# A change to a kernel

A Trainium2 kernel in Tile. Each change is traced through the code before it is run; then its result is given, and at the end why.

## The inputs

From the reference program:

~~~python
D_MODEL = 2048
BATCH = 1
SEQ = 512
DEPTH = 1
CHUNK = 64
Q_BLOCK = 128
MIX_WIDTH = D_MODEL
DIFF_HEADS = 4
DIFF_QK_DIM = 128
DIFF_V_DIM = 2 * DIFF_QK_DIM
DIFF_WIDTH = DIFF_HEADS * DIFF_V_DIM
GMLP_CHUNK = 128
GMLP_GROUPS = 8
GMLP_GROUP_DIM = 128
GMLP_WIDTH = GMLP_GROUPS * GMLP_GROUP_DIM
IN_DIM = 3 * DIFF_HEADS * 2 * DIFF_QK_DIM // 2 * 2 // 2 * 1 + 0
IN_DIM = 2 * (DIFF_HEADS * 2 * DIFF_QK_DIM) + DIFF_WIDTH + 2 * GMLP_WIDTH
NUM_BUCKETS = 32
MAX_DISTANCE = 128
FFN_HIDDEN = ((8 * D_MODEL // 3 + 255) // 256) * 256
PLE_DIM = 256
EPS = 1e-6
NEG_INF = -1e30
kernel_name = "hybrid_diffattn_gmlp_chunk_causal_block"
_drawn_inputs = setup_inputs
def setup_inputs(seed: int = 0) -> dict:
    key = jax.random.key(seed)
    ks = jax.random.split(key, 24)
    f32 = jnp.float32
    nrm = lambda k, shape, s: jax.random.normal(k, shape, f32) * s
    gain = lambda k, shape: 1.0 + 0.05 * jax.random.normal(k, shape, f32)
    return {
        "x": jax.random.normal(ks[0], (BATCH, SEQ, D_MODEL), f32),
        "p": jax.random.normal(ks[1], (DEPTH, BATCH, SEQ, PLE_DIM), f32),
        "w_in": nrm(ks[2], (DEPTH, D_MODEL, IN_DIM), D_MODEL ** -0.5),
        "w_out": nrm(ks[3], (DEPTH, MIX_WIDTH, D_MODEL), MIX_WIDTH ** -0.5),
        "attn_norm_g": gain(ks[4], (DEPTH, D_MODEL)),
        "ffn_norm_g": gain(ks[5], (DEPTH, D_MODEL)),
        "final_norm_g": gain(ks[6], (D_MODEL,)),
        "lambda_q1": nrm(ks[7], (DEPTH, DIFF_QK_DIM), 0.1),
        "lambda_k1": nrm(ks[8], (DEPTH, DIFF_QK_DIM), 0.1),
        "lambda_q2": nrm(ks[9], (DEPTH, DIFF_QK_DIM), 0.1),
        "lambda_k2": nrm(ks[10], (DEPTH, DIFF_QK_DIM), 0.1),
        "subln_g": gain(ks[11], (DEPTH, DIFF_V_DIM)),
        "rel_bias": nrm(ks[12], (NUM_BUCKETS, DIFF_HEADS), 0.2),
        "gmlp_ln_g": gain(ks[13], (DEPTH, GMLP_WIDTH)),
        "gmlp_ln_b": nrm(ks[14], (DEPTH, GMLP_WIDTH), 0.02),
        "gmlp_ws": nrm(ks[15], (DEPTH, GMLP_GROUPS, GMLP_CHUNK, GMLP_CHUNK), GMLP_CHUNK ** -0.5),
        "gmlp_b": gain(ks[16], (DEPTH, GMLP_GROUPS, GMLP_CHUNK)),
        "ffn_w1": nrm(ks[17], (DEPTH, D_MODEL, FFN_HIDDEN), D_MODEL ** -0.5),
        "ffn_w3": nrm(ks[18], (DEPTH, D_MODEL, FFN_HIDDEN), D_MODEL ** -0.5),
        "ffn_w2": nrm(ks[19], (DEPTH, FFN_HIDDEN, D_MODEL), FFN_HIDDEN ** -0.5),
        "pl_w_up": nrm(ks[20], (DEPTH, PLE_DIM, D_MODEL), PLE_DIM ** -0.5),
        "pl_w_gate": nrm(ks[21], (DEPTH, D_MODEL, D_MODEL), D_MODEL ** -0.5),
    }
def setup_inputs(seed=0):
    import zlib
    import numpy as np
    out = dict(_drawn_inputs(seed))
    spreads = {}
    factors = {'lambda_k1': 3.912,
     'lambda_q2': 3.816,
     'gmlp_ln_g': 3.485,
     'gmlp_ln_b': 8.0,
     'gmlp_b': 3.154,
     'ffn_norm_g': 3.08,
     'subln_g': 4.478}
    for name, (base, spread) in spreads.items():
        noise = np.random.default_rng([zlib.crc32(name.encode()), seed]).standard_normal(out[name].shape)
        drawn = base * np.exp(spread * noise) if base else spread * noise
        out[name] = __import__('jax').numpy.asarray(drawn.astype(out[name].dtype))
    for name, factor in factors.items():
        out[name] = (out[name] * factor).astype(out[name].dtype)
    return out
~~~

## The kernel

This version passes the check below. Parts that the changes do not touch are left out, as marked.

~~~python
import math
from contextlib import ExitStack, nullcontext
import numpy as np
import concourse.bass as bass
import concourse.tile as tile
from concourse import mybir
from concourse.masks import make_identity
from concourse._compat import with_exitstack
F32 = mybir.dt.float32
F32R = mybir.dt.float32r
AF = mybir.ActivationFunctionType
ALU = mybir.AluOpType
AX = mybir.AxisListType
PSUM = bass.MemoryType.PSUM
DRAM = bass.MemoryType.DRAM
P = 128
D = 2048
T = 512
KT = D // P
# ... lines 20 to 23 left out
HID = 5632
HT = HID // P
EPS = 1e-6
NEG = -1e30
CK = 4
SKEW = 2
AHEAD = 4
# ... lines 31 to 36 stand in the diff
TAB = 3 * P
BIAS_W = 5 * P
EDGES = (8, 12, 16, 23, 32, 46, 64, 91)
def bucket(rel):
# ... lines 41 to 51 stand in the diff
    nc = tc.nc
    const = ctx.enter_context(tc.tile_pool(name="const", bufs=1))
    sm = ctx.enter_context(tc.tile_pool(name="sm", bufs=4))
    dr = ctx.enter_context(tc.tile_pool(name="dr", bufs=1, space=DRAM))
    pt = ctx.enter_context(tc.tile_pool(name="pt", bufs=2, space=PSUM))
    ctx.enter_context(tc.tile_pool(name="pad", side="right", bufs=1)).tile([P, 24], F32, name="pad")
    ident = const.tile([P, P], F32, name="ident")
    make_identity(nc, ident)
# ... lines 60 to 63 left out
    gain = const.tile([P, 2, KT], F32, name="gain")
# ... lines 65 to 67 left out
    side, bias = [], []
# ... lines 69 to 76 left out
    def drain_side():
        while side:
            tick()
    recent, loaded, product = [], [], []
    def behind():
        stack = ExitStack()
        for i in recent + product:
            stack.enter_context(tc.issue_after(i.ins))
        return stack
    def following(fn, *a):
        with behind():
            fn(*a)
    def split(dst, src, scale=None):
        hi, lo = dst
        if scale is None:
            recent[:] = (nc.scalar.copy(out=hi, in_=src),
                         nc.vector.tensor_tensor(out=lo, in0=src, in1=hi.bitcast(F32),
                                                 op=ALU.subtract))
        else:
            nc.scalar.activation(hi, src, AF.Copy, scale=scale)
            nc.vector.scalar_tensor_tensor(out=lo, in0=src, scalar=scale, in1=hi.bitcast(F32),
                                           op0=ALU.mult, op1=ALU.subtract)
    def pool(name, side=None, **kw):
        return tc.tile_pool(name=name, side=side, reuse_waits="tile", **kw)
    wraw = 3
    def load_w(src, n):
        raw = rp.tile([P, CK, 256], F32, name="raw", bufs=wraw)
        hi = wp.tile([P, CK, 256], F32R, name="whi", bufs=2)
        lo = wp.tile([P, CK, 256], F32R, name="wlo", bufs=2)
# ... lines 106 to 108 left out
    def gemm(w, op, evac, pg, before=None):
        nk = w.shape[1]
        ps = pg.tile([P, 2, T], F32, name="ps")
        for k0 in range(0, nk, CK):
            n = min(CK, nk - k0)
            with tc.high_priority(PRIO):
                hi, lo = load_w(w[:, k0:k0 + n], n)
            if before:
                before(k0)
            for j in range(n):
                k = k0 + j
                for m in range(2):
                    ms = slice(m * P, (m + 1) * P)
                    for i, (a, b) in enumerate(((hi, 0), (hi, 1), (lo, 0))):
                        nc.tensor.matmul(ps[:, m], lhsT=a[:, j, ms], rhs=op[k][:, b],
                                         start=k == 0 and i == 0,
                                         stop=k == nk - 1 and i == 2)
                if j % 2 or n < CK:
                    tick()
        for m in range(2):
            evac(m, ps[:, m])
    def op_tile(pool):
        return pool.tile([P, 2, T], F32R, name="op", bufs=KT)
    def seven(o):
        return lambda i, x, s: o[:, i, x, s * P:(s + 1) * P]
    def moving7(pool, bufs, tmp, src, scales):
        t = tmp.tile([P, 8, 256], F32, name="t8", bufs=1)
        for i, (u, v) in enumerate(((slice(0, 8, 7), scales[0]), (slice(5, 7), scales[1]))):
            nc.scalar.activation(t[:, u], src[:, i].rearrange("p (n q) -> p n q", n=2), AF.Copy,
                                 scale=v)
        for o, x, y, f in ((1, 7, 6, ALU.add), (2, 1, 0, ALU.subtract), (4, 0, 7, ALU.subtract),
                           (3, 5, 2, ALU.subtract)):
            nc.vector.tensor_tensor(t[:, o], t[:, x], t[:, y], op=f)
# ... lines 142 to 175 stand in the diff
            return pp.tile([P, 2, T], F32, name="c", bufs=3)
        def later(n, fn, *a):
            todo.setdefault(now + n, []).append((fn, a))
        def load(pool, src, name, bufs):
            t = pool.tile([P, 2, T], F32, name=name, bufs=bufs)
# ... lines 181 to 211 stand in the diff
            if i == 0:
                sub(held[c][0], held[c][1], x)
            elif i == 2:
                sub(held[c][1], held[c][2], held[c][1])
            elif i == 5:
                sub(held[c][0], x, held[c][0])
            return o
        acc, ready, kept = {}, {}, []
        ahead = 2
# ... lines 221 to 236 stand in the diff
                    for k, x, y in order:
# ... lines 238 to 252 stand in the diff
            def multiply(s, c, whi, wlo, p):
                for e in range(2):
# ... lines 255 to 325 stand in the diff
                return
            h = int(n == "c21")
            for s in range(2):
                nc.scalar.activation(t[:, s], (acc if h else t)[:, s], AF.Silu,
                                     scale=r[0][:, 2 * h + s:2 * h + s + 1])
# ... lines 331 to 339 stand in the diff
            self.first = True
            self.n = n
        def add(self, src, tp, bufs=2, tag="aT"):
            if self.first:
                nc.scalar.activation(self.acc, src, AF.Square)
                self.first = False
            else:
                sq = tp.tile([P, T], F32, name="sq", tag=tag, bufs=bufs)
                nc.scalar.activation(sq, src, AF.Square)
                nc.gpsimd.tensor_tensor(self.acc, self.acc, sq, op=ALU.add)
        def token(self):
            with behind():
                return self._token()
        def _token(self):
            ps = pt.tile([P, T], F32, name="pt")
            for t in range(4):
                nc.tensor.matmul(ps[:, t:t + 1], lhsT=self.acc[:, t * P:(t + 1) * P],
                                 rhs=ones[:, 0:1], start=True, stop=True)
            r = const.tile([P, 4], F32, name="rt")
            rsqrt(ps[:, 0:4], 4, self.n, r)
            return r
# ... lines 361 to 372 left out
    xop, xs, rt = [], [], []
    zqk = dr.tile([3, P, 2, T], F32, name="zqk")
    zg = dr.tile([2, 2, P, 2, T], F32, name="zg")
    with pool("osm", bufs=1) as osm:
        pcp, pap, pbp = (pool(n, side="right", bufs=1) for n in ("p0", "p1", "p2"))
        pc, pa, pb = pcp.__enter__(), pap.__enter__(), pbp.__enter__()
        pp = ctx.enter_context(ppp := ExitStack()).enter_context(
            pool("ppx", bufs=1, space=PSUM))
        rms = Rms(D, pc.tile([P, T], F32, name="acc"))
# ... lines 382 to 399 left out
            t = pa.tile([P, 4, 256], F32, name="t4")
# ... lines 401 to 408 left out
        def stationary(c, o):
            def at(i, x, s):
                if 0 < i < 5:
                    return o[:, i - 1, x, s * P:(s + 1) * P]
                n = s + (2 if i == 6 else 0)
                return xop[2 * c + (i > 0)][:, x, n * P:(n + 1) * P]
            return at
        load_x(1)
        ps = [pp.tile([P, 2, T], F32, name="c", bufs=3) for _ in range(3)]
        def load_w4(src):
            raw = pb.tile([P, CK, 256], F32, name="raw", bufs=3)
            hi = pa.tile([P, CK, 256], F32R, name="whi", bufs=2)
            lo = pa.tile([P, CK, 256], F32R, name="wlo", bufs=2)
# ... lines 422 to 436 left out
        sop = []
# ... lines 438 to 448 left out
        for k0 in range(0, KT, CK):
            hi, lo = load_w4([([(slice(0, CK), w_in[1, :, k0:k0 + CK])], slice(0, CK))])
            if k0 == 0:
                store(0, "c21")
                store(1, "c12")
            for j in range(CK):
                products(ps[2], hi, lo, j, k0 + j)
        store(2, "c21")
        pbp.__exit__(None, None, None)
        pap.__exit__(None, None, None)
        pcp.__exit__(None, None, None)
# ... lines 460 to 466 stand in the diff
            u, f = int(n[1]) - 1, int(n[2]) - 1
            for s in range(2):
                nc.scalar.activation(t[:, s], (t if acc is None else acc)[:, s],
                                     AF.Copy if g else AF.Gelu_apprx_tanh,
                                     scale=rt[0][:, 2 * u + s:2 * u + s + 1])
# ... lines 472 to 480 stand in the diff
    rp = wp = wpp.__enter__()
    pscp = pool("psc", bufs=1, space=PSUM)
    psc = pscp.__enter__()
    pgp = pool("pg", bufs=2, space=PSUM)
    pg = pgp.__enter__()
    pa = pool("pa", side="right", bufs=2)
    hp = pa.__enter__()
    def pair():
        return hp.tile([P, 2, T], F32, name="z", bufs=8)
# ... lines 490 to 521 left out
        ps = pt.tile([P, T], F32, name="pt")
        nc.tensor.matmul(ps, lhsT=ones, rhs=diag.rearrange("p t q -> p (t q)"), start=True,
                         stop=True)
        nc.scalar.copy(out=rb, in_=ps)
# ... lines 526 to 545 left out
            ps = pt.tile([P, T], F32, name="pt")
# ... lines 547 to 566 left out
    def mixed_tile():
        return hp.tile([P, T], F32, name="mixed", tag="mixed", bufs=KT)
    def scaled(dst):
        def evac(m, ps):
            nc.vector.tensor_tensor(dst[:, m], ps, rb, op=ALU.mult)
        return evac
    def attention(h, qT, kT):
# ... lines 574 to 576 left out
        for i in range(4):
# ... lines 578 to 597 left out
            at = hp.tile([P, T], F32, name="at")
# ... lines 599 to 603 left out
            ps = pt.tile([P, T], F32, name="pt")
# ... lines 605 to 609 left out
            po = pt.tile([P, T], F32, name="pt")
# ... lines 611 to 614 left out
            on = hp.tile([P, 256], F32, name="on")
# ... lines 616 to 621 left out
            ps = pt.tile([P, T], F32, name="pt")
# ... lines 623 to 644 left out
            ps = pt.tile([P, T], F32, name="pt")
# ... lines 646 to 660 left out
    held = []
# ... lines 662 to 676 left out
    for j in range(4):
        zu = pair()
        gemm(w_in[8 + j], xop, scaled(zu), pg)
        gated(j, zu)
    drain_side()
    mop = []
    for k in range(KT):
        o = op_tile(opa)
        split((o[:, 0], o[:, 1]), mixed[k])
        mop.append(o)
# ... lines 687 to 706 stand in the diff
            xr = hq.tile([P, T], F32, name="xr")
            nc.gpsimd.dma_start(out=xr, in_=xT[:, 2 * j + m])
            nc.vector.tensor_tensor(ho[:, m], ps, xr, op=ALU.add)
            if j < KP - 1:
# ... lines 711 to 860 stand in the diff
        with behind() if g and not ends else nullcontext():
            nc.scalar.activation(t, src, AF.Sigmoid)
        nc.vector.tensor_tensor(t, t, o, op=ALU.mult)
        end = nc.vector.tensor_tensor(t, t, h, op=ALU.add)
        if not ends:
            later(2 if g else 1, both, t, u, f)
            return
        if n == "c11":
            both(t, u, f)
        else:
            squares(t, u, f, half)
        with tc.issue_after(end.ins):
            for fn in waiting:
                fn()
        waiting.clear()
        scale = final(u, *([half] if half in (0, 1) else []))
        if half == 0:
            waiting.append(scale)
# ... lines 879 to 889 stand in the diff
    def squares(t, u, f, s):
        tc.keep_in_program_order(nc.scalar.activation(
            pt.tile([P, T], F32, name="pt"), t, AF.Square,
# ... lines 893 to 900 stand in the diff
        scaled_up.add((u, f))
        t = res[u, f]
        nc.vector.tensor_tensor(t, t, gains_b[0][:, f:f + 1].broadcast_to([P, 2, T]), op=ALU.mult)
    def final(u, *half):
        half = half or range(2)
        i, n = 2 * u + half[0], len(half)
        ss = sm.tile([P, 2], F32, name="fs", bufs=2)
        nc.vector.tensor_reduce(out=ss[:, :n], in_=ssq[:, i:i + n], axis=AX.X, op=ALU.add)
        r = rsqrt(ss[:, :n], n, D)
        def scale():
            for f in (0, 2, 1, 3):
                t = res[u, f]
                for e, s in enumerate(half):
                    if (u, f) in scaled_up:
                        nc.scalar.activation(t[:, s], t[:, s], AF.Copy, scale=r[:, e:e + 1])
                    else:
                        nc.vector.scalar_tensor_tensor(out=t[:, s], in0=t[:, s],
                                                       scalar=r[:, e:e + 1],
                                                       in1=gains_b[2][:, f - 2],
                                                       op0=ALU.mult, op1=ALU.mult)
# ... lines 921 to 940 stand in the diff
    return np.ascontiguousarray(a.T.reshape(-1, P, a.shape[0]).transpose(1, 0, 2))
def _weight(w):
    k, m = w.shape
    return np.ascontiguousarray(w.reshape(k // P, P, m // 256, 256).transpose(2, 1, 0, 3))
def _weight_nat(w):
    k, m = w.shape
    t = w.reshape(k // P, P, m // T, T).transpose(2, 1, 0, 3)
    return np.ascontiguousarray(t).reshape(m // T, P, k // P * 2, 256)
def _weight7(w1, w3):
# ... lines 950 to 955 stand in the diff
    a = {k: np.asarray(v) for k, v in inputs.items()}
    onehot = np.zeros((NB, TAB), np.float32)
# ... lines 958 to 964 stand in the diff
        "w_in": _weight(np.concatenate([w_in[:, :2 * GW], w_in[:, 3 * GW:4 * GW]], axis=1)),
        "w_vg": _weight7(*(np.concatenate([w_in[:, n * GW + h * T:n * GW + (h + 1) * T]
# ... lines 967 to 975 stand in the diff
        "subg": _features(a["subln_g"][0]),
        "lam_v": np.stack([a["lambda_q1"][0], a["lambda_k1"][0], a["lambda_q2"][0],
# ... lines 978 to 995 left out
~~~

## The check

Each version is built for the chip and then run in the instruction-level simulator with its race detector on. The run must end, and the outputs must be finite and agree with the reference within bounds. A version can fail by a data race, a semaphore race, a deadlock, NaN or inf, wrong values, a read of memory that it has not written, or a refusal by the build. The simulator fills memory that was never written with NaN and refuses most reads of bytes that still belong to an earlier tile. Tile gives a tile its slot at its first write; tiles of one tag take their slots in the order in which the code first writes them, while other ready work may be reordered; a deadlock over slots is found when the kernel is built. The race detector takes semaphore waits and drains, with what follows from them, as order. Queue order serves between TensorE's matmuls and transposes, except in the row-tile case below; on another engine it does not order a compute instruction's write after an earlier compute instruction's read, whatever the distance. It also counts as data races, when nothing orders them, two engines on one PSUM bank and 32-partition quadrant, reads included; two matmuls from different row tiles of one tiling mode into one bank and quadrant; and two Pool instructions in which different Q7 cores both read or both write the same 16 partitions, the cores being counted from each operand's start partition. A wait on an engine's compute instruction covers its earlier compute instructions. Most reads of SBUF or PSUM bytes last written under another tensor's name are refused, padding included.

## Change 1, to the kernel above

~~~diff
--- before.py
+++ after.py
@@ -31,6 +31,7 @@
 EARLY = 5
 RAWS = 4
 PRIO = 80
+LEAD = 4
 FIRST = 4
 XB = 12
 KP = KT // 2
@@ -41,11 +42,22 @@
     n = abs(rel)
     b = n if n < 8 else 7 + sum(n >= e for e in EDGES)
     return b + (NB // 2 if rel > 0 else 0)
-class Lazy:
-    def __init__(self, items, base):
-        self.items, self.base = items, base
-    def __getitem__(self, i):
-        return self.items[self.base + i]
+class Phase:
+    def __init__(self, w=None, groups=(), op=None, done=None, late=False, pre=None, plain=None,
+                 at=None, order=None):
+        self.order = order
+        self.w, self.groups, self.op, self.done, self.late = w, groups, op, done, late
+        self.pre, self.plain, self.at = pre, plain, at or {}
+        self.steps = [(self, -1, f, 0) for f in range(plain[1].shape[0])] if plain else []
+        self.first = []
+        for g, (_, _, kw) in enumerate(groups):
+            self.first.append(len(self.steps))
+            for lead, lag in ((0, 1), (2, 3), (4, 5), (6, None)):
+                for c in range(kw + (lag is not None)):
+                    if c < kw:
+                        self.steps.append((self, g, lead, c))
+                    if lag is not None and c:
+                        self.steps.append((self, g, lag, c - 1))
 @with_exitstack
 def block_kernel(ctx: ExitStack, tc: tile.TileContext, out, xT, pT, w_in, w_vg, w_out, w13, w2,
                  w_up, w_gate, gains, fgain, subg, lam_v, rel_bias, onehot, lng, lnb, wsT, bsp):
@@ -142,34 +154,18 @@
         o = pool.tile([P, 7, 2, 256], F32R, name="op7", bufs=bufs)
         nc.scalar.copy(out=o[:, :, 0], in_=t[:, 0:7])
         nc.vector.tensor_tensor(o[:, :, 1], t[:, 0:7], o[:, :, 0].bitcast(F32), op=ALU.subtract)
-        return seven(o)
-    def moving7_plain(pool, tmp, src):
-        a11, a21, a12, a22 = (src[:, i, n:n + 256] for i in range(2) for n in (0, 256))
-        t, v = tmp(), tmp()
-        for o, x, y, f in ((t[:, 0], a21, a22, ALU.add), (t[:, 1], t[:, 0], a11, ALU.subtract),
-                           (v[:, 0], a12, t[:, 1], ALU.subtract),
-                           (v[:, 1], a11, a21, ALU.subtract)):
-            nc.vector.tensor_tensor(o, x, y, op=f)
-        o = pool.tile([P, 7, 2, 256], F32R, name="op7", bufs=1)
-        split((o[:, 0, 0], o[:, 0, 1]), a11)
-        split((o[:, 1:3, 0], o[:, 1:3, 1]), t)
-        split((o[:, 3:5, 0], o[:, 3:5, 1]), v)
-        split((o[:, 5:7, 0], o[:, 5:7, 1]), src[:, 1].rearrange("p (n q) -> p n q", n=2))
-        return seven(o)
-    def winograd(rp, hp, bp, tp, pp, op, w, late, done, at, extra=None, nraw=3, nhalf=3):
-        ng = w.shape[0]
-        steps = []
-        if extra:
-            eop, ew, evac = extra
-            steps = [(-1, f, 0) for f in range(ew.shape[0])]
-        kw = KP // 2
-        for g in range(ng):
-            for lead, lag in ((0, 1), (2, 3), (4, 5), (6, None)):
-                for c in range(kw + (lag is not None)):
-                    if c < kw:
-                        steps.append((g, lead, c))
-                    if lag is not None and c:
-                        steps.append((g, lag, c - 1))
+        return o
+    def sums7(at, eng):
+        for o, x, y, f in ((1, 7, 6, ALU.add), (4, 0, 7, ALU.subtract), (2, 1, 0, ALU.subtract),
+                           (3, 5, 2, ALU.subtract)):
+            eng.tensor_tensor(at(o), at(x), at(y), op=f)
+    def stream(rp, hp, bp, tp, pp, phases, nraw=3, nhalf=3, kmax=KP // 2):
+        steps = [s for f in phases for s in f.steps]
+        at, n = {}, 0
+        for f in phases:
+            for k, v in f.at.items():
+                at.setdefault(n + k, []).extend(v)
+            n += len(f.steps)
         todo = {}
         now = 0
         def bank():
@@ -181,31 +177,33 @@
             with tc.high_priority(PRIO):
                 nc.sync.dma_start(out=t, in_=src)
             return t
-        def raw(g, b, c, name="raw"):
-            src = w[g, :, b, 2 * c:2 * c + 2]
-            return load(bp, src, name, kw) if b == 1 else load(rp, src, name, nraw)
+        def raw(f, g, b, c, name="raw"):
+            n, k, _ = f.groups[g]
+            c = f.order[c] if f.order else c
+            src = f.w[n, :, b, k + 2 * c:k + 2 * c + 2]
+            return load(bp, src, name, kmax) if b == 1 else load(rp, src, name, nraw)
         def sub(o, x, y):
             nc.vector.tensor_tensor(o, x, y, op=ALU.subtract)
         held = {}
-        def halves(i=0, c=0):
+        def halves(late=False, c=0):
             return tuple(
-                (bp.tile([P, 2, T], F32R, name=n, tag="b12", bufs=kw) if i == 6 and late and
-                 c >= nhalf else hp.tile([P, 2, T], F32R, name=n, bufs=nhalf)) for n in ("whi", "wlo"))
-        def prepare(g, i, c):
+                (bp.tile([P, 2, T], F32R, name=n, tag="b12", bufs=kmax) if late and c >= nhalf
+                 else hp.tile([P, 2, T], F32R, name=n, bufs=nhalf)) for n in ("whi", "wlo"))
+        def prepare(f, g, i, c):
             if g < 0:
-                x = load(rp, ew[i], "raw", nraw)
+                x = load(rp, f.plain[1][i], "raw", nraw)
             elif i == 0:
-                x = raw(g, 0, c)
-                t1 = tp.tile([P, 2, T], F32, name="t1", bufs=kw)
-                held[c] = [t1, raw(g, 1, c, "b12")]
+                x = raw(f, g, 0, c)
+                t1 = tp.tile([P, 2, T], F32, name="t1", bufs=kmax)
+                held[c] = [t1, raw(f, g, 1, c, "b12")]
             elif i == 2:
-                held[c].append(raw(g, 3, c))
+                held[c].append(raw(f, g, 3, c))
                 sub(held[c][0], held[c][2], held[c][0])
             elif i == 5:
-                x = raw(g, 2, c)
+                x = raw(f, g, 2, c)
             if g >= 0 and i not in (0, 5):
                 x = held[c][{1: 0, 2: 0, 3: 2, 4: 1, 6: 0}[i]]
-            o = halves(i if g == ng - 1 else 0, c)
+            o = halves(f.late and g == len(f.groups) - 1 and i == 6, c)
             split(o, x)
             if g < 0:
                 return o
@@ -221,16 +219,20 @@
         def prepare_step(n):
             with tc.high_priority(PRIO) if n < FIRST * ahead else nullcontext():
                 ready[n] = prepare(*steps[n])
+            if n + LEAD < len(steps) and steps[n + LEAD][0].pre:
+                f, *a = steps[n + LEAD]
+                f.pre(*a)
         for n in range(len(steps) + ahead):
             now = n - ahead
-            plain = now >= 0 and steps[now][0] < 0
+            plain = now >= 0 and steps[now][1] < 0
             if n < len(steps) and not plain:
                 prepare_step(n)
             if now < 0:
                 continue
-            g, i, c = steps[now]
+            f, g, i, c = steps[now]
             if plain:
-                kept = ready.pop(now)
+                eop, _, evac = f.plain
+                halfs = ready.pop(now)
                 for s in range(2):
                     p = bank()
                     order = [(k, x, y) for y in range(2) for k in range(2) for x in range(2 - y)]
@@ -238,15 +240,15 @@
                         for t in range(2):
                             u = 2 * s + t
                             product[:] = [nc.tensor.matmul(
-                                p[:, t], lhsT=eop[k][x][:, u * P:(u + 1) * P], rhs=kept[y][:, k],
+                                p[:, t], lhsT=eop[k][x][:, u * P:(u + 1) * P], rhs=halfs[y][:, k],
                                 start=(k, x, y) == order[0], stop=(k, x, y) == order[-1])]
                     evac(i, s, p)
-                kept = []
                 if n < len(steps):
                     prepare_step(n)
                 for fn, a in at.pop(now, []) + todo.pop(now, []):
                     fn(*a)
                 continue
+            kw = f.groups[g][2]
             whi, wlo = ready.pop(now)
             if c == 0:
                 acc[i] = bank() if i in (0, 1, 5) else acc.pop(i - 2)
@@ -255,71 +257,71 @@
                     k = 2 * c + e
                     for x, y in ((0, whi), (1, whi), (0, wlo)):
                         product[:] = [nc.tensor.matmul(
-                            p, lhsT=op[k](i, x, s), rhs=y[:, e],
+                            p, lhsT=f.op(g, k)(i, x, s), rhs=y[:, e],
                             start=k == 0 and i in (0, 1, 5) and (x, y) == (0, whi),
-                            stop=k == KP - 1 and y is wlo, skip_group_check=True)]
-            if late and g == ng - 1 and i == 6:
+                            stop=k == 2 * kw - 1 and y is wlo, skip_group_check=True)]
+            if f.late and g == len(f.groups) - 1 and i == 6:
                 kept.append((c, whi, wlo))
                 if c == kw - 1:
                     for s in range(2):
                         for a in kept:
                             multiply(s, *a, acc[i][:, s])
-                        done(g, i, acc[i][:, s], later, s)
+                        f.done(g, i, acc[i][:, s], later, s)
             else:
                 for s in range(2):
                     multiply(s, c, whi, wlo, acc[i][:, s])
                 if c == kw - 1:
-                    done(g, i, acc[i], later)
+                    f.done(g, i, acc[i], later)
             for fn, a in at.pop(now, []) + todo.pop(now, []):
                 fn(*a)
-        def rest():
-            while todo:
-                n = min(todo)
-                for fn, a in todo.pop(n):
-                    fn(*a)
-                if n > now + 2:
-                    yield
-            yield
-        return rest()
+        while todo:
+            for fn, a in todo.pop(min(todo)):
+                fn(*a)
     def add(o, x, y, eng=None):
         (eng or nc.vector).tensor_tensor(o, x, y, op=ALU.add)
-    def combine(tile, finish, urgent=None, last=None):
+    def combine(tile, finish, urgent=None):
         res = {}
-        def new(n):
-            res[n] = tile(n)
+        def new(g, n):
+            res[n] = tile(g, n)
             return res[n]
         def done(g, i, acc, later, s=slice(None)):
             if i < 3:
-                nc.scalar.copy(out=new(("c11", "c22", "c12")[i]), in_=acc)
+                nc.scalar.copy(out=new(g, ("c11", "c22", "c12")[i]), in_=acc)
             elif i < 6:
                 n = ("c12", "c22", "c11")[i - 3]
                 add(res[n], acc, res[n])
-                later(1, following if g == last else (lambda fn, *a: fn(*a)), finish, g, n, res[n],
-                      later)
+                later(1, finish, g, n, res[n], later)
             else:
                 if s in (0, slice(None)):
-                    new("c21")
+                    new(g, "c21")
                 with tc.high_priority(10 * PRIO) if g == urgent else nullcontext():
                     finish(g, "c21", res["c21"], later, s, acc)
         return done
-    def swiglu(ev, r, gd):
+    def swiglu(ev, sp, r, gs):
         c = {}
         def gate(n, m, h):
             for s in range(2):
                 nc.vector.scalar_tensor_tensor(out=n[:, s], in0=n[:, s], in1=m[:, s],
                                                scalar=r[0][:, 2 * h + s:2 * h + s + 1],
                                                op0=ALU.mult, op1=ALU.mult)
-        def turn(g, q, c12, c22):
+        def turn(q, c12, c22):
             ps = pt.tile([P, T], F32, name="pt")
             for t in range(4):
                 nc.tensor.transpose(ps[:, t * P:(t + 1) * P],
                                     (c12, c22)[t // 2][:, t % 2, q * P:(q + 1) * P], ident)
             if q % 2 == 0:
-                c["t"] = gl.tile([P, 2, T], F32, name="gl", bufs=2)
-            nc.scalar.copy(out=c["t"][:, q % 2], in_=ps)
-            if q % 2:
-                nc.scalar.dma_start(out=gd[4 * g + q - 1:4 * g + q + 1].rearrange("k p t -> p k t"),
-                                    in_=c["t"])
+                c[q] = sp[0].tile([P, 8, 256], F32, name="t8", bufs=2)
+            nc.scalar.copy(out=c[q // 2 * 2][:, 5:7] if q % 2 else c[q][:, 0:8:7],
+                           in_=ps.rearrange("p (n q) -> p n q", n=2))
+        def spread(j, q):
+            t = c[q]
+            sums7(lambda n: t[:, n], nc.gpsimd)
+            for n in range(0, 7, 2):
+                m = min(2, 7 - n)
+                o = (ev[0].tile([P, 2, 2, 256], F32R, name="o7", tag="c21", bufs=1) if n % 4 else
+                     sp[0].tile([P, 2, 2, 256], F32R, name="o7", bufs=1))
+                split((o[:, :m, 0], o[:, :m, 1]), t[:, n:n + m])
+                nc.gpsimd.dma_start(out=gs[j, :, n:n + m], in_=o[:, :m].bitcast(F32))
         def finish(g, n, t, later, s=None, acc=None):
             c[n] = t
             if n not in ("c11", "c21"):
@@ -331,9 +333,10 @@
             later(1, gate, c["c22" if h else "c12"], t, h)
             if h:
                 for q in range(4):
-                    later(3 + q, turn, g, q, c["c12"], c["c22"])
-        return combine(lambda n: ev[0].tile([P, 2, T], F32, name=n, bufs=1), finish,
-                       last=HT // 4 - 1)
+                    later(3 + q, turn, q, c["c12"], c["c22"])
+                for q in range(2):
+                    later(5 + 3 * q, spread, 2 * g + q, 2 * q)
+        return combine(lambda g, n: ev[0].tile([P, 2, T], F32, name=n, bufs=1), finish)
     class Rms:
         def __init__(self, n, acc):
             self.acc = acc
@@ -460,7 +463,7 @@
         cbp = pool("cb", side="right", bufs=1)
         cb = cbp.__enter__()
         z = {}
-        def result(n):
+        def result(g, n):
             z[n] = (ca if n in ("c12", "c21") else cb).tile([P, 2, T], F32, name=n)
             return z[n]
         def finish_z(g, n, t, later, s=None, acc=None):
@@ -472,9 +475,9 @@
             if not g:
                 nc.gpsimd.dma_start(out=zg[u, f], in_=t)
         with pool("w7x", bufs=1) as w7, pool("b7x", bufs=1) as b7:
-            for _ in winograd(w7, w7, b7, b7, pp, sop, w_vg, False, combine(result, finish_z),
-                              {2: [(lambda: rt.append(rms.token()), ())]}):
-                pass
+            stream(w7, w7, b7, b7, pp, [Phase(
+                w_vg, [(g, 0, KP // 2) for g in range(2)], lambda g, k: sop[k],
+                combine(result, finish_z), at={2: [(lambda: rt.append(rms.token()), ())]})])
         ppp.close()
     rt = rt[0]
     wpp = pool("wpa", bufs=2)
@@ -687,20 +690,30 @@
     pa.__exit__(None, None, None)
     cbp.__exit__(None, None, None)
     cap.__exit__(None, None, None)
-    hd = dr.tile([KP, P, 2, T], F32, name="hd")
-    gd = dr.tile([HT, P, T], F32, name="gd")
-    gl = ctx.enter_context(pool("gl", side="right", bufs=1))
-    sap = pool("sa", side="right", bufs=1)
-    sa = sap.__enter__()
+    gs = dr.tile([HT // 2, P, 7, 2, 256], F32, name="gs")
+    hnat = dr.tile([4, 2, P, 2, T], F32, name="hnat")
+    upd = dr.tile([4, 2, P, 2, T], F32, name="upd")
+    sa = ctx.enter_context(pool("sa", side="right", bufs=1))
     pbp = pool("pb", side="right", bufs=2)
     hp = pbp.__enter__()
     pcp = pool("pc", side="right", bufs=2)
     hq = pcp.__enter__()
-    rms = Rms(D, gl.tile([P, 2, T], F32, name="gl", bufs=2)[:, 0])
-    fop = []
+    rms = Rms(D, hp.tile([P, T], F32, name="acc", bufs=1))
+    sop = []
     kept = []
     def ffn_op(pool, bufs, j, t):
-        fop.append(moving7(pool, bufs, hp, t, [gain[:, 1, k:k + 1] for k in (2 * j, 2 * j + 1)]))
+        sop.append(moving7(pool, bufs, hp, t, [gain[:, 1, k:k + 1] for k in (2 * j, 2 * j + 1)]))
+    def to_natural(j, t):
+        for u in range(2):
+            ps = pt.tile([P, T], F32, name="pt")
+            for n in range(4):
+                nc.tensor.transpose(ps[:, n * P:(n + 1) * P],
+                                    t[:, n % 2, (2 * u + n // 2) * P:(2 * u + n // 2 + 1) * P],
+                                    ident)
+            o = hp.tile([P, 2, 256], F32, name="hn", bufs=2)
+            nc.scalar.copy(out=o, in_=ps.rearrange("p (t q) -> p t q", t=2))
+            nc.gpsimd.dma_start(out=hnat[j // 2, u, :, :, (j % 2) * 256:(j % 2 + 1) * 256], in_=o)
+            yield
     for j in range(KP):
         ho = hp.tile([P, 2, T], F32, name="ho", bufs=KP - EARLY)
         def evac(m, ps):
@@ -711,150 +724,167 @@
                 rms.add(ho[:, m], hq, 1)
         left = []
         gemm(w_out[j], mop, evac if j < KP - 1 else lambda *a: left.append(a), pg)
+        drain_side()
         if j < EARLY:
             ffn_op(sa, EARLY, j, ho)
         else:
             kept.append((j, ho))
         if j < KP - 1:
-            nc.gpsimd.dma_start(out=hd[j], in_=ho)
+            side.append(to_natural(j, ho))
     wpp.__exit__(None, None, None)
     opp.__exit__(None, None, None)
-    with pool("b7", bufs=1) as b7, pool("t7", bufs=1) as t7, pool("w7", bufs=1) as w7, \
-            ExitStack() as more:
-        r, ev = [], []
-        upd = dr.tile([4, 2, P, 2, T], F32, name="upd")
-        pop = []
-        pr = gl.tile([P, 2, T], F32, name="gl", bufs=2)
+    b7, t7, w7 = (ctx.enter_context(pool(n, bufs=1)) for n in ("b7", "t7", "w7"))
+    r, ev, sp, ev2 = [], [], [], []
+    pop = [[], []]
+    def load_p(high=False):
+        pr = b7.tile([P, 2, T], F32, name="pr", tag="b12", bufs=KP // 2)
         nc.sync.dma_start(out=pr, in_=pT)
+        o = [t7.tile([P, 2, T], F32R, name="pop", tag="t1", bufs=KP // 2) for _ in range(2)]
         for k in range(2):
-            pop.append([t7.tile([P, T], F32R, name="pop", tag="t1", bufs=KP // 2)
-                        for _ in range(2)])
+            pop[k][:] = [o[k][:, x] for x in range(2)]
+            with tc.high_priority(PRIO) if high else nullcontext():
+                split(pop[k], pr[:, k])
+    load_p(True)
+    with tc.issue_after(recent[1].ins):
+        for a in left:
+            evac(*a)
+    side.append(to_natural(KP - 1, ho))
+    pcp.__exit__(None, None, None)
+    pgp.__exit__(None, None, None)
+    pscp.__exit__(None, None, None)
+    sb = ctx.enter_context(pool("sb", bufs=1))
+    pp = ctx.enter_context(pool("pp", bufs=1, space=PSUM))
+    def evac_u(f0, tile):
+        def evac(f, s, ps):
+            o = tile(s)
             with tc.high_priority(PRIO):
-                split(pop[k], pr[:, k])
-        with tc.issue_after(recent[1].ins):
-            for a in left:
-                evac(*a)
-        nc.gpsimd.dma_start(out=hd[KP - 1], in_=ho)
-        pcp.__exit__(None, None, None)
-        pgp.__exit__(None, None, None)
-        pscp.__exit__(None, None, None)
-        sb = more.enter_context(pool("sb", bufs=1))
-        pp = more.enter_context(pool("pp", bufs=1, space=PSUM))
-        def evac_u(f, s, ps):
-            for t in range(2):
-                o = b7.tile([P, T], F32, name="up", tag="b12", bufs=KP // 2)
-                with tc.high_priority(PRIO):
-                    nc.vector.tensor_copy(out=o, in_=ps[:, t])
-                nc.scalar.dma_start(out=upd[f, s, :, t], in_=o)
-        def swap():
-            pbp.__exit__(None, None, None)
-            evp = pool("ev", side="right", bufs=1)
-            ev.extend([evp.__enter__(), evp])
-        def late(*a):
-            with behind():
-                ffn_op(*a)
-        def last_squares():
-            with behind():
-                for m in range(2):
-                    rms.add(kept[-1][1][:, m], b7, KP // 2, "b12")
-        at = {}
-        for n, fn, *a in ((0, last_squares), (2, lambda: r.append(rms.token())), (4, swap),
-                          *((i, late, sb, KP - EARLY, *a) for i, a in enumerate(kept))):
-            at.setdefault(n, []).append((fn, a))
-        rest = winograd(w7, w7, b7, t7, pp, fop, w13, False, swiglu(ev, r, gd), at,
-                        (pop, w_up, evac_u))
-    pgp = pool("pg2", bufs=2, space=PSUM)
-    pg = pgp.__enter__()
-    wraw = 2
-    lower = []
-    def stack(name):
-        lower.append(pool(name, bufs=1))
-        return lower[-1].__enter__()
-    rp, ga, gc, wp, pu, gb = (stack(n) for n in ("rpb", "goa", "goc", "wpb", "pu", "gob"))
-    gsp = [pool(f"gs{i}", side="right", bufs=1) for i in range(2)]
-    gs = [a.__enter__() for a in gsp]
-    nk = HT // 4
-    gop = []
-    hT = []
-    hop = []
-    hnat = dr.tile([4, 2, P, 2, T], F32, name="hnat")
-    ph = None
-    def load_g(n):
-        for k in range(len(gop), n, 2):
-            t = gl.tile([P, 2, T], F32, name="gl", bufs=2) if ph or k == 2 else \
-                gs[k // 2 % 2].tile([P, 2, T], F32, name="gs")
-            nc.gpsimd.dma_start(out=t, in_=gd[k:k + 2].rearrange("k p t -> p k t"))
+                for t in range(2):
+                    (nc.vector.tensor_copy if t else nc.scalar.copy)(out=o[:, t], in_=ps[:, t])
+            nc.scalar.dma_start(out=upd[f0 + f, s], in_=o)
+        return evac
+    def swap():
+        drain_side()
+        pbp.__exit__(None, None, None)
+        ev.append(ctx.enter_context(pool("ev", side="right", bufs=1)))
+        spp = pool("sp", side="right", bufs=1)
+        sp.extend([spp.__enter__(), spp])
+    def late(*a):
+        with behind():
+            ffn_op(*a)
+    def last_squares():
+        with behind():
+            for m in range(2):
+                rms.add(kept[-1][1][:, m], b7, KP // 2, "b12")
+    def jobs(*items):
+        d = {}
+        for n, fn, *a in items:
+            d.setdefault(n, []).append((fn, a))
+        return d
+    up1 = Phase(plain=(pop, w_up[0:2], evac_u(0, lambda s: b7.tile(
+        [P, 2, T], F32, name="up", tag="b12", bufs=KP // 2))), at=jobs(
+            (0, last_squares), (0, late, sb, KP - EARLY, *kept[0]),
+            (1, late, sb, KP - EARLY, *kept[1]), (1, lambda: r.append(rms.token())),
+            (2, late, sb, KP - EARLY, *kept[2]), (3, swap)))
+    up_proj = Phase(w13, [(g, 0, KP // 2) for g in range(HT // 4)], lambda g, k: seven(sop[k]),
+                    swiglu(ev, sp, r, gs))
+    kws = (4, 4, 3)
+    h = {}
+    def load_h(u, f):
+        t = ev[0].tile([P, 2, T], F32, name=f"c{u + 1}{f + 1}", bufs=1) if f < 2 else \
+            ev2[0].tile([P, 2, T], F32, name="d", bufs=4)
+        nc.gpsimd.dma_start(out=t, in_=hnat[f, u])
+        h[u, f] = t
+    def open_ev2():
+        sp[1].__exit__(None, None, None)
+        ev2.append(ctx.enter_context(pool("ev2", side="right", bufs=1)))
+        for f in (2, 3):
+            for u in range(2):
+                load_h(u, f)
+    def load_s(g, i, c):
+        if g % 2 == 0:
+            k = 2 * sum(kws[:g // 2]) + 2 * c
             for e in range(2):
-                u = (k + e) % (nk + 1)
-                p, n = (ga, 2) if u < 2 else (gb, 6) if u < 8 else (gc, nk - 7)
-                o = p.tile([P, 2, T], F32R, name="gop", bufs=n)
-                with tc.high_priority(PRIO) if k < 4 else nullcontext():
-                    split((o[:, 0], o[:, 1]), t[:, e])
-                gop.append(o)
-    def gate_op(tmp):
-        j = len(hop)
-        s7 = ctx.enter_context(pool(f"s{j}", side="right", bufs=1))
-        hop.append(moving7_plain(s7, tmp, hT[j]))
-    def to_natural(j, hn):
-        for u in range(2):
+                nc.gpsimd.dma_start(out=sop[2 * c + e][:, i], in_=gs[k + e, :, i])
+    def done2(g, i, acc, later, s=slice(None)):
+        u, f = ((0, 0), (1, 1), (0, 1), (0, 1), (1, 1), (0, 0), (1, 0))[i]
+        f += g % 2 * 2
+        with tc.high_priority(PRIO):
+            add(h[u, f], acc, h[u, f])
+        if g > 3 and i > 2:
+            nc.gpsimd.dma_start(out=hnat[f, u], in_=h[u, f])
+    place = {0: 6, 1: 7, 2: 0, 3: 1, 6: 2, 7: 3, 4: 4, 5: 5}
+    order = (0, 1, 3, 2)
+    t7g = {}
+    def turn_h(j, a):
+        if a == "tg":
+            t = (ev2[0].tile([P, 4, 256], F32, name="tg", bufs=1),
+                 b7.tile([P, 4, 256], F32, name="tg", tag="b12", bufs=KP // 2))
+        else:
+            t = [ev[0].tile([P, 4, 256], F32, name=n, bufs=1) for n in ("c11", "c21")]
+        t7g[j] = t
+        for e in range(2):
             ps = pt.tile([P, T], F32, name="pt")
-            for t in range(2):
-                for e in range(2):
-                    i = 2 * t + e
-                    nc.tensor.transpose(ps[:, i * P:(i + 1) * P],
-                                        hT[j][:, e, (2 * u + t) * P:(2 * u + t + 1) * P], ident)
-            o = hn()
-            nc.scalar.copy(out=o, in_=ps.rearrange("p (t q) -> p t q", t=2))
-            nc.scalar.dma_start(out=hnat[j // 2, u, :, :, (j % 2) * 256:(j % 2 + 1) * 256], in_=o)
-            yield
-    side.append(rest)
-    for b in range(4):
-        for j in range(KP):
-            def before(k0):
-                nonlocal ph
-                if b == 0 and j == 0 and k0 == 8:
-                    drain_side()
-                    gsp[1].__exit__(None, None, None)
-                    gsp[0].__exit__(None, None, None)
-                    ev[1].__exit__(None, None, None)
-                    sap.__exit__(None, None, None)
-                    ph = ctx.enter_context(pool("ph", side="right", bufs=1))
-                if b == 0 and k0 == 8:
-                    t = ph.tile([P, 2, T], F32, name="hT", bufs=KP)
-                    with tc.issue_after(loaded[0].ins):
-                        nc.sync.dma_start(out=t, in_=hd[j])
-                    hT.append(t)
-                if b == 0 and j == 0:
-                    load_g(min(nk + 1, k0 + 2 * CK))
-                elif b < 3 and j == KP - 1:
-                    load_g((b + 1) * nk + k0)
-                elif b > 0 and j == 0:
-                    load_g(min(HT, (b + 1) * nk + 1))
-                if b == 3 and 0 < j < 7 and k0 == 0:
-                    gate_op(lambda: pu.tile([P, 2, 256], F32, name="t4", bufs=2))
-            def evac2(m, ps):
-                nc.vector.tensor_tensor(hT[j][:, m], ps, hT[j][:, m], op=ALU.add)
-            gemm(w2[j, :, b * nk:(b + 1) * nk], Lazy(gop, b * nk), evac2, pg, before)
-            if b == 3 and j < KP - 1:
-                side.append(to_natural(j, lambda: pu.tile([P, 2, 256], F32, name="hn", bufs=2)))
-    drain_side()
-    for a in reversed(lower):
-        a.__exit__(None, None, None)
-    pgp.__exit__(None, None, None)
-    w7, b7, v7, t7 = (ctx.enter_context(pool(n, bufs=1)) for n in ("w7g", "b7g", "v7g", "t7g"))
-    pp = ctx.enter_context(pool("ppg", bufs=1, space=PSUM))
+            for n in range(4):
+                nc.tensor.transpose(ps[:, n * P:(n + 1) * P], h[n // 2, j // 2][
+                    :, n % 2, (j % 2) * 256 + e * P:(j % 2) * 256 + (e + 1) * P], ident)
+            ps = ps.rearrange("p (n q) -> p n q", n=2)
+            if e:
+                nc.scalar.copy(out=t[1][:, 1:3], in_=ps)
+            else:
+                nc.scalar.copy(out=t[0][:, 0], in_=ps[:, 0])
+                nc.scalar.copy(out=t[1][:, 3], in_=ps[:, 1])
+    def sum_h(j, eng):
+        sums7(lambda n: t7g[j][n // 4][:, n % 4], eng)
+    def split_h(j, n):
+        o, t = sop[place[j]], t7g[j][n]
+        if n:
+            split((o[:, 4:7, 0], o[:, 4:7, 1]), t[:, 0:3])
+        else:
+            split((o[:, 0:4, 0], o[:, 0:4, 1]), t)
+    n5 = 133
+    dve, gps = nc.vector, nc.gpsimd
+    down = Phase(w2, [(m, 2 * sum(kws[:n]), kw) for n, kw in enumerate(kws) for m in range(2)],
+                 lambda g, k: seven(sop[k]), done2, pre=load_s, at=jobs(
+                     (1, load_h, 0, 0), (6, load_h, 0, 1), (6, load_h, 1, 1), (10, load_h, 1, 0),
+                     (12, open_ev2),
+                     (n5 + 1, turn_h, 0, "tg"), (n5 + 2, sum_h, 0, gps),
+                     (n5 + 3, split_h, 0, 0), (n5 + 3, split_h, 0, 1),
+                     (n5 + 4, turn_h, 1, "tg"), (n5 + 5, sum_h, 1, gps),
+                     (n5 + 6, split_h, 1, 0), (n5 + 6, split_h, 1, 1),
+                     (n5 + 8, turn_h, 2, "tg"), (n5 + 9, sum_h, 2, gps),
+                     (n5 + 10, turn_h, 3, "c"), (n5 + 11, sum_h, 3, gps),
+                     (n5 + 13, split_h, 2, 0), (n5 + 14, split_h, 3, 0),
+                     (n5 + 17, load_p),
+                     (n5 + 18, split_h, 2, 1), (n5 + 18, turn_h, 6, "tg"),
+                     (n5 + 19, split_h, 3, 1), (n5 + 19, sum_h, 6, gps), (n5 + 19, turn_h, 7, "c"),
+                     (n5 + 20, sum_h, 7, dve), (n5 + 20, split_h, 6, 0)))
+    up2 = Phase(plain=(pop, w_up[2:4], evac_u(2, lambda s: ev[0].tile(
+        [P, 2, T], F32, name=("c12", "c22")[s], bufs=1))), at=jobs(
+            (0, split_h, 6, 1), (0, split_h, 7, 0), (0, split_h, 7, 1),
+            (0, turn_h, 4, "tg"), (0, sum_h, 4, gps),
+            (1, turn_h, 5, "c"), (1, sum_h, 5, dve),
+            (1, split_h, 4, 0), (1, split_h, 4, 1)))
+    assert down.first[5] == n5
     res = {}
     ssq = const.tile([P, 4, 4], F32, name="ssq")
+    ahead = {}
+    def extra(tag):
+        return {"b12": b7, "raw": w7, "tg": ev2[0], "d": ev2[0]}[tag].tile(
+            [P, 2, T], F32, name="last", tag=tag, bufs={"raw": 3, "tg": 1}.get(tag, 4))
+    def load_last(u, f, *tags):
+        ahead[u, f] = [extra(n) for n in tags]
+        for t, d in zip(ahead[u, f], (upd, hnat)):
+            nc.sync.dma_start(out=t, in_=d[f, u])
     def finish(g, n, t, later, half=None, acc=None):
         u, f = int(n[1]) - 1, 2 * g + int(n[2]) - 1
         res[u, f] = t
         src = t if acc is None else acc
         if half in (0, 1):
-            t, (o, h) = t[:, half], (x[:, half] for x in ahead[u])
-        elif g and n == "c11":
-            o, h = ahead[u]
+            t, (o, h) = t[:, half], (x[:, half] for x in ahead[u, f])
+        elif g:
+            o, h = ahead[u, f]
         else:
-            o, h = (gl.tile([P, 2, T], F32, name="gl", bufs=2) for _ in range(2))
+            o, h = (ev2[0].tile([P, 2, T], F32, name="d", bufs=4) for _ in range(2))
             nc.sync.dma_start(out=o, in_=upd[f, u])
             nc.sync.dma_start(out=h, in_=hnat[f, u])
         ends = g and n in ("c11", "c21")
@@ -879,11 +909,6 @@
         else:
             scale()
     waiting = []
-    ahead = {}
-    def load_last(u, pool, tag, bufs):
-        ahead[u] = [pool.tile([P, 2, T], F32, name="last", tag=tag, bufs=bufs) for _ in range(2)]
-        for t, d in zip(ahead[u], (upd, hnat)):
-            nc.sync.dma_start(out=t, in_=d[2, u])
     def both(t, u, f):
         for s in range(2):
             squares(t[:, s], u, f, s)
@@ -893,8 +918,8 @@
             accum_out=ssq[:, 2 * u + s, f:f + 1]))
     gains_b = {}
     scaled_up = set()
-    def load_gains(f, pool, tag, bufs):
-        gains_b[f] = t = pool.tile([P, 2, T], F32, name="gb", tag=tag, bufs=bufs)
+    def load_gains(f):
+        gains_b[f] = t = extra("b12" if f else "d")
         nc.scalar.dma_start(out=t, in_=fgain[f * T:(f + 2) * T].partition_broadcast(P).rearrange(
             "p (a q) -> p a q", a=2))
     def scale_up(u, f):
@@ -921,20 +946,20 @@
                 nc.sync.dma_start(out=out[:, i:i + n, f * T:(f + 1) * T],
                                   in_=t[:, half[0]:half[0] + n])
         return scale
-    def spare():
-        return t7.tile([P, 2, 256], F32, name="t4", tag="t1", bufs=KP // 2)
-    last = to_natural(KP - 1, lambda: gl.tile([P, 2, 256], F32, name="gl", bufs=2))
-    for _ in winograd(w7, v7, b7, t7, pp, hop, w_gate, True,
-                      combine(lambda n: ph.tile([P, 2, T], F32, name="hT", bufs=KP), finish, 1),
-                      {0: [(gate_op, (spare,))] * 2,
-                       2: [(following, (next, last))], 3: [(following, (next, last))],
-                       29: [(load_gains, (0, ph, "hT", KP))],
-                       36: [(scale_up, (0, 0))], 38: [(scale_up, (0, 1))],
-                       40: [(scale_up, (1, 0))], 41: [(scale_up, (1, 1))],
-                       46: [(load_last, (0, b7, "b12", KP // 2))],
-                       51: [(load_last, (1, w7, "raw", 3))],
-                       50: [(load_gains, (2, gl, "gl", 2))]}, nhalf=2):
-        pass
+    def result(g, n):
+        return ev2[0].tile([P, 2, T], F32, name="d", bufs=4) if g else \
+            ev[0].tile([P, 2, T], F32, name=n, bufs=1)
+    gate = Phase(w_gate, [(g, 0, KP // 2) for g in range(2)],
+                 lambda g, k: seven(sop[place[2 * order[k // 2] + k % 2]]),
+                 combine(result, finish, 1), True, order=order, at=jobs(
+                     (0, split_h, 5, 0), (0, split_h, 5, 1),
+                     (29, load_gains, 0),
+                     (36, scale_up, 0, 0), (38, scale_up, 0, 1),
+                     (40, scale_up, 1, 0), (41, scale_up, 1, 1),
+                     (43, load_last, 0, 3, "b12", "b12"), (46, load_last, 1, 3, "b12", "b12"),
+                     (47, load_last, 1, 2, "tg", "raw"), (49, load_gains, 2),
+                     (50, load_last, 0, 2, "raw", "raw")))
+    stream(w7, w7, b7, t7, pp, [up1, up_proj, down, up2, gate])
 def _features(a):
     return np.ascontiguousarray(a.reshape(-1, P).T)
 def _tokens(a):
@@ -950,6 +975,9 @@
     k, m = w1.shape
     t = np.stack([w1, w3]).reshape(2, k // 256, 2, P, m // T, T).transpose(4, 3, 2, 0, 1, 5)
     return np.ascontiguousarray(t.reshape(m // T, P, 4, k // 256, T))
+def _halves(w):
+    t = w.reshape(w.shape[0], -1, 2, T).transpose(0, 2, 1, 3)
+    return [t[:, n].reshape(w.shape[0], -1) for n in range(2)]
 def kernel(**inputs):
     import concourse.bacc as bacc
     from concourse.bass_utils import run_bass_kernel_spmd
@@ -958,7 +986,6 @@
     for c in range(TAB - 1):
         onehot[bucket(c - 2 * P + 1), c] = 1.0
     w_in = a["w_in"][0]
-    wg = a["pl_w_gate"][0].reshape(D, 2, 2, T).transpose(0, 2, 1, 3)
     arrays = {
         "xT": _tokens(a["x"][0]),
         "pT": _tokens(a["p"][0, 0]),
@@ -967,9 +994,9 @@
                                            for n in (4, 2)], axis=1) for h in range(2))),
         "w_out": _weight(a["w_out"][0]),
         "w13": _weight7(a["ffn_w1"][0], a["ffn_w3"][0]),
-        "w2": _weight(a["ffn_w2"][0]),
+        "w2": _weight7(*_halves(a["ffn_w2"][0])),
         "w_up": _weight_nat(a["pl_w_up"][0]).reshape(4, P, 2, T),
-        "w_gate": _weight7(wg[:, 0].reshape(D, -1), wg[:, 1].reshape(D, -1)),
+        "w_gate": _weight7(*_halves(a["pl_w_gate"][0])),
         "gains": np.ascontiguousarray(np.stack([
             _features(a["attn_norm_g"][0]), _features(a["ffn_norm_g"][0])], axis=1)),
         "fgain": np.ascontiguousarray(a["final_norm_g"]),
~~~

### Trace

1. Hunks in order.
- `LEAD`, `Phase`: step lists per phase.
- `moving7` now returns `o`; `sums7` is new; `winograd` becomes `stream`, with `kmax` slots for tags `t1` and `b12`.
- `combine`, `swiglu`: `spread` writes split operands to DRAM `gs` through `t8` and `o7`.
- First stream: one `Phase`.
- W_out part: `to_natural` moves here and `hnat` replaces `hd`.
- FFN tail: pools `b7,t7,w7,sb,pp,ev,sp,ev2`; phases up1, up_proj, down, up2, gate.
- Host: `w2` and `w_gate` laid out by `_weight7(*_halves(...))`.

2. Step counts. A group with kw=4 has 8+8+8+4=28 steps, with kw=3 it has 21. Down has groups 4,4,4,4,3,3, so `first[5]`=112+21=133, and the assert holds. Down has 154 steps, so `n5 + 20`=153 is its last. Up1 has two steps; its key 3 (`swap`) falls on up_proj step 1, before the first evacuation at local step 5 opens `ev` tiles.

3. Do the weight indices match? `_weight7` gives [group, P, 4, k//256, T]; `w2` has 22 k pairs. Groups `(m, 2 * sum(kws[:n]), kw)` start at 0, 8, 16 with 8, 8, 6 pairs, 22 in all. `_halves` puts column blocks 2m and 2m+1 into group m, matching `f += g % 2 * 2`. `load_s` reads `gs[k + e]` from the same offsets.

4. Is `gs` the right operand? `turn` puts an even q into slots 0 and 7, an odd q into 5 and 6, as `moving7` does. `sums7` does 1=7+6, 4=0-7, 2=1-0, 3=5-2; each input exists before use. `spread` for pair 0 runs at +5, after turns at +3 and +4; pair 1 at +8, after +5 and +6. The last piece has m=1, covering index 6. Seven indices are written, and reads use i in 0..6.

5. Can the `gs` load run as a DMA? The destination is F32R and the source F32. The Trainium skill states that a float32r destination always casts and that casts need the GpSimd queue; `nc.gpsimd.dma_start(out=sop[2 * c + e][:, i]` is there. Values were already rounded, so the cast changes nothing.

6. Does `load_s` overwrite operands still needed? It is emitted for step n+4 while now=n-2, six steps ahead. At now=d0-6 the old group is at product 5, c=2, and the load is i=0. Up to d0-1 only i=0 and 1 are loaded while old 5 and 6 are read. Index 6 is reloaded in the new group. Old readers precede the new writer in program order, so Tile orders the write after them.

7. Gate operands in `sop`. Group 5 reads sop 0..5. `place` sends j=0,1 to 6,7, free since group 3. j=2,3 write indices 0:4 of sop 0,1 at +13 and +14, and product 3 ended at +11. Indices 4:7 are written at +18 and +19; product 6 with c=0 reads sop 0,1 at +18, before its jobs. sop 2,3 get 0:4 at +20 or later, and sop 4,5 after the group. `order` (0,1,3,2) gives places 6,7,0,1,2,3,4,5 and loads the weight pairs in the same order.

8. Are the h values final when transposed? f=0,1 finish at n5-1, and turn 0 is at n5+1. f=3 ends with product 4 at +15, and turn 6 is at +18. f=2 ends at +20, and turns 4 and 5 are in up2. `done2` adds products to c11, c22, c12, c12, c22, c11, c21, as `combine` does. `if g > 3 and i > 2` stores each h once, after its last add.

9. Slots of `b12` (4). Group 5 holds three, so `tg` takes the fourth. Tile 0 ends at +3, 1 at +6, 2 lives from +8 to +18; group 5 frees its three after product 4 is prepared, at now=+13. `pr` comes at +17. In gate group 1 (starts at 28), product 4 frees c0 and c1 by 43, where `load_last 0, 3` takes two; its finish at 44 frees them. `load_last 1, 3` takes two at 46, freed at 50. `load_gains 2` takes one at 49; the late halves for c=3 need two at 53. No tile waits on a later tile of the ring.

10. Slots of `t1`, `d`, `ev`. `t1`: at +17 one is held and `pop` takes two; in up2 two pops plus gate c0 and c1 make four. `d`: four h tiles leave by up2. Gains, c11, c22 and c12 then make four; c21 takes the gain slot after its last `scale_up` at 41. `ev`: `turn_h 3` takes c11 and c21 at +10, after turn 1 at +4 and the h stores; turn 7 follows `split_h 3, 1` in the list. up2 uses c12 and c22, free since turn 3. `open_ev2` at 12 closes `sp` after the last spread at 7.

11. PSUM. `pp` has three pairs of banks and `pt` two banks, eight in all; `pg` and `psc` are closed before. `evac_u` reads `ps[:, 0]` on ScalarE and `ps[:, 1]` on VectorE, different banks. `done2` has one PSUM input. Pool adds touch SBUF only.

12. Space, bytes per partition. Operands 8×14336=114688; b7 16384; t7 16384; w7 36864; ev 16384; sp 2×8192+4096=20480; total 221184, and ev2 (5×4096) gives the same. That exceeds 208 KiB (212992). But the old gate phase held 8×14336 + `ph` 32768 + `gl` 8192 + 12288 + 16384 + 16384 + 16384 = 217088 and passed, so the whole scratch reserve is not taken here. 229376-221184=8192 remains for const, `sm` and any reserve, whose full size is in lines left out. The growth of the peak is 4096, and the question stays open.

13. Early side work. `to_natural` for j is drained in the next iteration, while three `ho` slots rotate; the last is drained by `swap` before `pbp` closes. `kept` has three entries, so sop reaches eight by step 2, and product k=6 is first needed at step 7. The token of `rms` precedes `swap`.

14. Preloads at the end. `ahead[0,3]` is set at 43 and used at 44; `[1,3]` 46/50; `[0,2]` 50/52; `[1,2]` 47/55. All `both` jobs precede their `final`. The late-bound `sop` in the first stream's lambda is called before it is rebound.

15. No ordering, index or slot fault was found. The riskiest new access is `load_s` over live `sop`, closed by the index order in step 6. The remaining doubt is space, on which the printed lines do not decide. The forecast is a pass.

Verdict before the run: it passes the check (chance of passing: 73 in 100).

### Result

The version passed the check. It also gave the right result on a Trainium2 chip.

## Why change 1 passed

A near version deadlocked:

~~~text
DeadlockException: Deadlock detected!
Tile o7_11792 (needed by I-11793, InstTensorCopy from kernel.py::104) is waiting for a slot of tag 'c21' of pool 'ev' (bufs=1); all of that tag's slots are held by c21_11701.
Tile b12_12772 (needed by I-12773, InstDMACopy from kernel.py::178) is waiting for a slot of tag 'b12' (without tag= or offset=, a tile's tag is its name) of pool 'b7' (bufs=4); all of that tag's slots are held by b12_12254, b12_12276, b12_12316, b12_12355.
[cut]
~~~

From that version to this one (the hunks that bear on the fault; 4 others are left out):

~~~diff
--- before.py
+++ after.py
@@ -846,5 +846,5 @@
     down = Phase(w2, [(m, 2 * sum(kws[:n]), kw) for n, kw in enumerate(kws) for m in range(2)],
                  lambda g, k: seven(sop[k]), done2, pre=load_s, at=jobs(
-                     (1, load_h, 0, 0), (1, load_h, 1, 0), (6, load_h, 0, 1), (6, load_h, 1, 1),
+                     (1, load_h, 0, 0), (6, load_h, 0, 1), (6, load_h, 1, 1), (10, load_h, 1, 0),
                      (12, open_ev2),
                      (n5 + 1, turn_h, 0, "tg"), (n5 + 2, sum_h, 0, gps),
~~~

The fragile place is tag `c21` of pool `ev`, which has one slot. Once `gate` has read up_proj's own last `c21` at `down` step 0, two users compete for it. `spread` writes its `o7` pieces for n=2 and n=6 there (`tag="c21", bufs=1`). `load_h(1, 0)` takes it through `name=f"c{u + 1}{f + 1}"`.

The last up_proj group ends at step L, and `down` step 0 is L+1. `later(5 + 3 * q, spread, ...)` therefore runs at down steps 4 and 7. Here `(10, load_h, 1, 0)` comes after both, so each `o7` has written and released the slot first. The tile is not needed until product 6 of group 0, which ends at step 27.

The near version had `(1, load_h, 1, 0)`. Its `c21_11701` took the slot before `o7_11792` asked for it, exactly as the message says. `h[1, 0]` keeps collecting sums through group 4 and is read by `turn_h 1` at n5+4. Group 4 needs `gs[20]` and `gs[21]` through `load_s`, and the last up_proj group's two `spread` calls write those, in part from `o7` tiles in that slot. That closes a cycle. The blocked `b12_12772` is likely a downstream weight load.

The rule is given with the check: one tag's slots go in the order of first writes. The code's step numbers decide it. On the chip the version also gave the right result.

The trace in hindsight. The forecast was right. Recounted and holding: 133 and 154 steps, the product ends +11 and +15, the `b12` times 43, 44, 46, 50 and 53, and the totals 221184 and 217088.

Steps 9 and 10 carried the pass, but step 10 left out the decisive pair. It places the last `spread` at 7 and checks the `c21` slot only for `turn_h 3` and turn 7. It never sets `o7` with `tag="c21"` against `load_h(1, 0)` at 10. Step 15 names `load_s` as the riskiest access, while the near run failed on that slot.

The result settles step 12's open space question, which rested on left-out lines: the build found room.

To carry over. When a long-lived tile is loaded into a one-slot tag that another phase's delayed jobs still use under `tag=`, convert both to one step count and check that the last short-lived user is written first. Then ask whether releasing the long-lived tile depends on that user's output.
